# A change to a kernel

A Trainium2 kernel in raw Bass. Each change is traced through the code before it is run; then its result is given, and at the end why.

## The inputs

From the reference program:

~~~python
D_MODEL = 1024
BATCH = 1
SEQ = 512
DEPTH = 2
HEAD_DIM = 64
FOURIER_WIDTH = D_MODEL // 4
FOURIER_CH = HEAD_DIM
N_FOURIER_GROUPS = FOURIER_WIDTH // FOURIER_CH
ATTN_WIDTH = D_MODEL // 2
N_Q_HEADS = ATTN_WIDTH // HEAD_DIM
N_KV_HEADS = 2
KV_WIDTH = N_KV_HEADS * HEAD_DIM
MEM_WIDTH = D_MODEL // 4
N_MEM_HEADS = MEM_WIDTH // HEAD_DIM
N_MEM = 256
MIX_WIDTH = FOURIER_WIDTH + ATTN_WIDTH + MEM_WIDTH
IN_WIDTH = FOURIER_WIDTH + ATTN_WIDTH + 2 * KV_WIDTH + MEM_WIDTH
WINDOW = 128
BLOCK = 128
ROPE_THETA = 10000.0
D_FF = -(-8 * D_MODEL // (3 * 256)) * 256
EPS = 1e-6
NEG_INF = -1e30
D_FF_2 = 2816
NORM_EPS = 1e-6
LRU_WIDTH = 512
LRU_HEADS = 8
LRU_HEAD_DIM = LRU_WIDTH // LRU_HEADS
LRU_CONV_WIDTH = 4
LRU_C = 8.0
MLA_HEADS = 8
QK_NOPE_DIM = 64
QK_ROPE_DIM = 32
V_HEAD_DIM = 64
Q_LORA_RANK = 384
KV_LORA_RANK = 256
Q_BLOCK = 128
CONV_CH = 512
CONV_WIDTH = 31
N_BRANCH = 3
IN_A = 2 * LRU_WIDTH
IN_B = Q_LORA_RANK + KV_LORA_RANK + QK_ROPE_DIM
def setup_inputs(seed=0):
    out = dict(first_inputs(seed))
    for name, value in second_inputs(seed + 1).items():
        if name != "x":
            out[name + "_2"] = value
    return out
def setup_inputs(seed=0):
    import zlib
    import numpy as np
    out = dict(_drawn_inputs(seed))
    spreads = {}
    factors = {'sink': 8.0,
     'ffn1_norm_2': 8.0,
     'mix_norm_2': 4.463,
     'lru_conv_b_2': 2.886,
     'lru_b_gate_2': 25.369,
     'q_norm_2': 8.0,
     'kv_norm_2': 8.0,
     'conv_dw_b_2': 20.977,
     'conv_ln_g_2': 64.0,
     'conv_ln_b_2': 64.0,
     'conv_b_out_2': 47.665,
     'ffn2_norm_2': 8.0,
     'final_norm_2': 21.48,
     'b_in_2': 2.826}
    for name, (base, spread) in spreads.items():
        noise = np.random.default_rng([zlib.crc32(name.encode()), seed]).standard_normal(out[name].shape)
        drawn = base * np.exp(spread * noise) if base else spread * noise
        out[name] = __import__('jax').numpy.asarray(drawn.astype(out[name].dtype))
    for name, factor in factors.items():
        out[name] = (out[name] * factor).astype(out[name].dtype)
    return out
~~~

## The kernel

This version passes the check below. Parts that the changes do not touch are left out, as marked.

~~~python
from contextlib import ExitStack
import numpy as np
import concourse.bass as bass
from concourse import mybir
F32 = mybir.dt.float32
F32R = mybir.dt.float32r
I32 = mybir.dt.int32
ALU = mybir.AluOpType
ACT = mybir.ActivationFunctionType
P = 128
DEPTH = 2
SEQ = 512
# ... lines 13 to 18 left out
HEAD = 64
# ... lines 20 to 26 left out
MLA_HEADS = 8
QK = 96
PE_DIM = 32
# ... lines 30 to 32 left out
IN_C = IN_B + Q_RANK + KV_RANK + PE_DIM
# ... lines 34 to 43 left out
PARAM_ROWS = [
    ("g_pre_mix", 8), ("g_mem", 8), ("g_grp", 8), ("g_post_mix", 8), ("g_pre_ffn", 8),
    ("g_post_ffn", 8), ("ffn1_norm", 8), ("mix_norm", 8), ("b_a", 8), ("b_b", 5), ("b_kpe", 1),
# ... lines 47 to 52 left out
    at, columns = 0, {}
# ... lines 54 to 58 left out
    at = -(-at // P) * P
    columns["dw_w"] = (at, P)
    return columns, at // P + DEPTH
def rope_frequencies():
    half1 = HEAD // 2
    f1 = np.exp(np.float32(-np.log(10000.0)) * np.arange(half1, dtype=np.float32) * np.float32(2.0 / HEAD))
# ... lines 65 to 71 stand in the diff
    for r in range(n):
        base, j = r - r % (2 * half), r % (2 * half)
        if j < half:
            m[base + j + half, r] = -1.0
        else:
            m[base + j - half, r] = 1.0
    return m
CONSTS = {}
def constants():
    parts = []
    def add(name, a):
        wide = np.zeros((P, a.shape[1]), np.float32)
        wide[:a.shape[0]] = a
        CONSTS[name] = (sum(p.shape[1] for p in parts), a.shape[1])
        parts.append(wide)
    i = np.arange(P)
# ... lines 88 to 94 stand in the diff
    rot = rotate_half(P, HEAD // 2)
    add("rot_q", rot)
    for j in range(2):
        dup = np.zeros((P, P), np.float32)
        dup[HEAD * j + i % HEAD, i] = 1.0
        add(f"dup{j}", dup)
        add(f"rot_k{j}", dup @ rot)
    n = np.arange(HEAD)
    ang = 2 * np.pi * ((n[:, None] * n[None, :]) % HEAD) / HEAD
    for name, m in (("dft_cos", np.cos(ang) / 8.0), ("dft_sin", -np.sin(ang) / 8.0)):
        add(name, np.kron(np.eye(2), m).astype(np.float32))
    return np.ascontiguousarray(np.concatenate(parts, axis=1).astype(np.float32))
def sequence_dft():
    n = np.arange(SEQ // 2)
    k = np.concatenate([np.arange(0, SEQ, 2), np.arange(1, SEQ, 2)])
    ang = 2 * np.pi * ((n[:, None] * k[None, :]) % SEQ) / SEQ
    return np.ascontiguousarray(
        (np.stack([np.cos(ang), np.sin(ang)], axis=1) / np.sqrt(SEQ)).astype(np.float32))
class Tally:
    wrong = []
    carrier = None
    def __init__(self, eng_name):
        self.eng_name = eng_name
        self.n, self.turn, self.per_turn = {}, None, {}
        self.unit = self.split = self.group = 0
    def apart(self, eng):
        if self.turn is not None:
            eng.sem_inc(self.carrier, 1)
    def one(self, name, by=1):
        self.n[name] = self.n.get(name, 0) + by
        return by
    def now(self, name):
        value = self.n.get(name, 0)
        if self.turn is not None and self.per_turn.get(name, 0):
            value = self.turn * self.per_turn[name] + value
        return value
    def next(self, name, by=1):
        self.one(name, by)
        return self.now(name)
    def turns(self, eng, first, end, per_turn, label):
        start = dict(self.n)
        eng.sem_inc(self.carrier, 1)
        with eng.Fori(first, end) as turn:
            self.per_turn = per_turn
            self.turn = turn
# ... lines 140 to 142 left out
            yield turn
# ... lines 144 to 151 left out
            self.turn = None
# ... lines 153 to 175 left out
def two_blocks(nc, t, out):
# ... lines 177 to 179 left out
    def place(name, shape, dt=F32, at=None):
# ... lines 181 to 184 left out
        return nc.alloc_sbuf_tensor_at(name, shape, dt, offset=offset)
    KB = 1024
    ident = place("ident", [P, P])
    ones = place("ones", [P, P])
    rot_pe = place("rot_pe", [P, P])
# ... lines 190 to 204 left out
    cosT = place("cosT", [P, SEQ])
    sinT = place("sinT", [P, SEQ])
    X = place("X", [P, 4, SEQ])
# ... lines 208 to 224 left out
    REGION_B = top[0]
# ... lines 226 to 259 left out
        at = {"S1": 2 * slot, "S4": 2 * slot + 1, "A22": 4}[name]
# ... lines 261 to 265 left out
        at = ("S1", "S4").index(name)
# ... lines 267 to 284 left out
    def in_b(name, shape, dt=F32):
        at = b1[0]
        b1[0] += 4 * int(np.prod(shape[1:]))
        assert b1[0] <= top[0]
        return place(name, shape, dt, at=at)
# ... lines 290 to 317 left out
    REGION_T = b1[0]
# ... lines 319 to 326 left out
    craw = place("craw", [P, 6, SEQ], at=REGION_B + 32 * KB)
# ... lines 328 to 331 left out
    q_head = place("q_head", [P, MLA_HEADS, SEQ], at=REGION_T)
    kv_head = place("kv_head", [P, MLA_HEADS, SEQ], at=REGION_T + 16 * KB)
    v_head = place("v_head", [P, TC, MLA_HEADS * HEAD], at=REGION_T + 32 * KB)
# ... lines 335 to 339 left out
    def window_quads(q, k, v):
        quads = []
        for kv in range(2):
            for b in range(TC):
                first, end = max(b - 1, 0), min(b + 2, TC)
                rows = []
                for r in range(4):
                    half, chunk = (r // 2) * HEAD, 2 * kv + r % 2
                    rows.append((q[half:half + HEAD, chunk, b * P:(b + 1) * P],
                                 k[half:half + HEAD, kv, first * P:end * P]))
                vs = [[v[:, j, kv * HEAD:(kv + 1) * HEAD]] * 2 for j in range(first, end)]
# ... lines 351 to 354 left out
    def memory_quads(q, k, v):
        quads = []
        for pair in range(MEM_HEADS // 2):
            for c in range(2):
                rows = []
                for r in range(4):
                    half, b = (r // 2) * HEAD, 2 * c + r % 2
                    rows.append((q[half:half + HEAD, pair, b * P:(b + 1) * P], k[half:half + HEAD, pair, :]))
                vs = [[v[:, j, h * HEAD:(h + 1) * HEAD] for h in (2 * pair, 2 * pair + 1)] for j in range(MEM // P)]
# ... lines 364 to 369 left out
    with stack:
        G = [stack.enter_context(nc.psum_tensor(f"products{i}", [P, 2, SEQ], F32)) for i in range(2)]
        B4, B5, B6, B7 = (stack.enter_context(nc.psum_tensor(f"small{i}", [P, SEQ], F32)) for i in range(4))
        sems = {}
        def sem(name):
            sems[name] = stack.enter_context(nc.semaphore(name))
            return sems[name]
# ... lines 377 to 409 left out
        mem_loaded, c1_loaded, wf_zeroed, wf_loaded, dft_loaded = (
            sem(n) for n in ("mem_loaded", "c1_loaded", "wf_zeroed", "wf_loaded", "dft_loaded"))
# ... lines 412 to 417 stand in the diff
        t_ready, pt_ready, o_ready, o_used = (sem(n) for n in ("t_ready", "pt_ready", "o_ready", "o_used"))
        fill_done, fill_read = sem("fill_done"), sem("fill_read")
        gate_zeroed, gate_loaded = sem("gate_zeroed"), sem("gate_loaded")
        branch_ready = sem("branch_ready")
        bias_done, xa_ready = sem("bias_done"), sem("xa_ready")
# ... lines 423 to 436 left out
        def col(name, l, c, last=P):
            first, step = columns[name]
            return params[0:last, l * step + first + c:l * step + first + c + 1]
        row_order = (3, 2, 1, 0)
        score_banks = [B4[:], B5[:], B6[:], B7[:]]
        fill_bank, out_bank = G[0][:, 0, :], G[0][:, 1, :]
        first_columns = G[1][:, 0, 0:n_first]
# ... lines 444 to 458 left out
        def turn_bank(n):
            return G[1][:, n % 2, :]
# ... lines 461 to 465 left out
        def mla_turn_bank(h, last=False):
            return (B4, B5)[h % 2][:] if last or h >= last_heads else turn_bank(h)
        mla_out = [G[0][:, 0, :], G[0][:, 1, :]]
# ... lines 469 to 477 left out
        def token_banks(p):
            return ([G[p][:, 0, :], G[p][:, 1, :], G[1 - p][:, 0, :], G[1 - p][:, 1, :]], [B4[:], B5[:], B6[:], B7[:]])
# ... lines 480 to 482 left out
        def z_bank(pair):
            return G[pair][:, 0, 0:HALF]
        def y_bank(pair):
            return G[pair][:, 1, 0:HALF]
        def w_bank(pair):
            return (B4, B5)[pair][:, 0:HALF]
# ... lines 489 to 501 left out
        def _(sp):
# ... lines 503 to 523 left out
            def head_unit(w, l, first, heads, width, nk):
# ... lines 525 to 529 left out
                for part in (slice(0, HEAD), slice(HEAD, width)):
                    n = heads * (part.stop - part.start)
                    for k in range(nk):
                        sp.dma_start(raw[:, s, at + k * n:at + (k + 1) * n].rearrange("p (h e) -> p h e", h=heads),
                                     src[:, k, first:first + heads, part]).then_inc(raw_loaded[s], 16)
# ... lines 535 to 604 left out
        def _(pe):
# ... lines 606 to 661 left out
            def by_tokens(hi, lo, halves, before, last_stage=False):
# ... lines 663 to 690 left out
                def turn(i, t):
# ... lines 692 to 812 left out
            def latent_attention(first_heads, other_heads, later_queries):
# ... lines 814 to 820 left out
                def turn(h, blocks, last=False):
# ... lines 822 to 828 left out
                def product(pair, blocks):
# ... lines 830 to 947 left out
            for l in range(DEPTH):
# ... lines 949 to 961 left out
                beside = sums_beside()
# ... lines 963 to 970 left out
                def keys(j):
                    for bank, name in ((B4, f"dup{j}"), (B5, f"rot_k{j}")):
                        if j:
                            pe.wait_ge(rot_used, c.next("rot_used"))
                        pe.matmul(bank[:], c1[name][:], zkv[:, 0, :], start=True, stop=True).then_inc(rot_ready, 1)
# ... lines 976 to 998 left out
                def rotated_queries(first):
                    pe.wait_ge(read_out[spare], c.next(f"read_out{spare}"))
                    for i in range(2):
                        pe.matmul(G[spare][:, i, :], c1["rot_q"][:], qT[:, first + i, :],
                                  start=True, stop=True).then_inc(rot_ready, 1)
# ... lines 1004 to 1009 left out
                pe.wait_ge(rot_used, c.next("rot_used", 2))
# ... lines 1011 to 1076 left out
                def score(i):
# ... lines 1078 to 1080 left out
                    if i == 0:
                        pe.wait_ge(rope_ready, c.next("rope_ready", 4))
                    if i == TC:
                        pe.wait_ge(rope_ready, c.next("rope_ready", 2))
# ... lines 1085 to 1090 left out
                for i in range(len(quads) + 1):
                    if i <= ahead_from:
                        score(i)
                    if i:
                        qd = quads[i - 1]
                        blocks = qd["n"] // P
                        def turn(j):
# ... lines 1098 to 1101 left out
                        def product(j):
# ... lines 1103 to 1130 left out
                def before(u, n, t, k):
                    if (u, n, t) == (0, 2, 0):
                        spread_groups(mix_totals[1:2], (B5[:],))
# ... lines 1134 to 1143 left out
            for l in range(DEPTH):
# ... lines 1145 to 1155 left out
                def recurrence_gates(i):
# ... lines 1157 to 1159 left out
                    for j in range(2):
                        pe.matmul((B4, B5, B6, B7)[i % 2 * 2 + j][:], gate_w[:, i, j, :], xa[:, i, :],
# ... lines 1162 to 1170 left out
                wide_n = P + PE_DIM
                piece([(P, [(k * wide_n, a_hi[:, k, :], a_lo[:, k, :]) for k in range(DC)])])
                piece([(QK, [(k * wide_n + HEAD, a_hi[:, k, :], a_lo[:, k, :]) for k in range(DC)])])
# ... lines 1174 to 1178 left out
                piece(full_two_parts, tell=max(sum(RANKS, ())),
                      hooks={(0, 2): rank_sums, (1, 5): lambda: spread_groups(totals, (B4[:], B5[:]))})
                pe.wait_ge(al_ready, c.next("al_ready", 2))
                def heads_piece(blocks, copied=False):
# ... lines 1183 to 1186 left out
                    for b, terms in enumerate(blocks):
                        for k, (still, moving) in enumerate(terms):
                            for q, (i, j) in enumerate(((0, 0), (0, 1), (1, 0))):
                                mm = pe.matmul(G[pair][:, b, :], still[i], moving[j],
# ... lines 1191 to 1195 left out
                def head_columns(k, width, heads, part):
# ... lines 1197 to 1200 left out
                    return [w[:, s, at + heads.start * size:at + heads.stop * size] for w in (w_hi, w_lo)]
                take_unit()
                keys, values = slice(0, HEAD), slice(HEAD, P)
                for g in range(2):
                    heads_piece([[(both(3 + k, slice((2 * g + b) * P, (2 * g + b + 1) * P)),
                                   head_columns(k, P, slice(0, MLA_HEADS), values)) for k in range(2)] for b in range(2)])
# ... lines 1207 to 1238 stand in the diff
                pe.wait_ge(branch_ready, c.next("branch_ready", LC))
                def eight(at):
                    return (P, [(at + k * P, a_hi[:, k, :], a_lo[:, k, :]) for k in range(DC)])
                def four(at, width, hi, lo):
                    return (P, [(at + k * width, hi[:, k, :], lo[:, k, :]) for k in range(LC)])
                for j in range(DC // 2):
                    for b in range(2):
# ... lines 1246 to 1249 left out
                        if (j, b) == (DC // 2 - 1, 0):
                            pe.wait_ge(conv_done, c.next("conv_done"))
                            for i in range(LC):
                                mm = pe.matmul(B4[:], ones[:], conv[:, i, :], start=i == 0, stop=i == LC - 1)
                            mm.then_inc(mean_ready, 1)
                    take_unit()
                    for b in range(2):
                        piece([four(b * P, 2 * P, ya_hi, ya_lo), four(UNIT // 2 + b * P, 2 * P, yb_hi, yb_lo)])
                        if (j, b) == (DC // 2 - 1, 0):
                            sum_groups([conv_squares[0]], columns=B5[:])
# ... lines 1260 to 1284 left out
        def _(act):
# ... lines 1286 to 1318 left out
            def highs_of_x(gain, l, fresh=True):
                for i in range(DC):
# ... lines 1321 to 1323 left out
                    act.activation(a_hi[:, i, :], xT[:, i, :], ACT.Copy, scale=col(gain, l, i)).then_inc(ah_ready, 1)
            def operand_and_squares(gain, l):
                split_hi()
                for i in range(DC):
                    act.wait_ge(x_ready, c.next("x_ready"))
                    c.apart(act)
                    act.activation(a_hi[:, i, :], xT[:, i, :], ACT.Copy, scale=col(gain, l, i)).then_inc(ah_ready, 1)
# ... lines 1331 to 1338 left out
            def high_and_square(chunks, gain):
                group_read()
                c.apart(act)
                for i in chunks if gain else ():
                    c.apart(act)
                    act.activation(a_hi[:, i, :], xT[:, i, :], ACT.Copy, scale=col(*gain, i)).then_inc(ah_ready, 1)
# ... lines 1345 to 1349 left out
            def seven():
# ... lines 1351 to 1382 left out
                for i in range(N_PLAIN):
# ... lines 1384 to 1403 left out
                    else:
# ... lines 1405 to 1409 left out
                        act.activation(X[:, 2:4, :], G[p][:], ACT.Copy).then_inc(read_out[p], c.one(f"read_out{p}"))
# ... lines 1411 to 1533 left out
            def latent_attention(leave, left):
                def exponentials(i, rows):
                    for r in rows if i < MLA_HEADS else ():
                        if r == row_order[0]:
                            act.wait_ge(m_ready, c.next("m_ready"))
                        tile, at = prob_of[i][:, mla_row(r)], 4 * i + r
                        e = act.activation(tile, tile, ACT.Exp, bias=stats[:, 3, at:at + 1], scale=QK ** -0.5,
                                           accum_out=stats[:, 1, at:at + 1])
                        if r == row_order[-1]:
                            e.then_inc(e_ready, 1)
                def turned(half, n, last=False):
                    act.wait_ge(t_ready, c.next("t_ready"))
                    act.activation(mla_turned[half][:, 0:n], mla_turn_bank(2 * pair + half, last)[:, 0:n],
                                   ACT.Copy).then_inc(pt_ready, 1)
                exponentials(0, row_order)
                exponentials(1, row_order)
                for pair in range(MLA_HEADS // 2):
                    b, a = 2 * pair + 2, 2 * pair + 3
                    if 2 * pair == last_heads:
                        split_hi()
                    if pair == 0:
                        turned(0, SEQ)
                        turned(1, SEQ)
                        exponentials(b, row_order)
                    else:
                        exponentials(b, (3,))
                        turned(0, SEQ)
                        exponentials(b, (2,))
                        turned(1, SEQ)
                        exponentials(b, (1, 0))
                    turned(0, SEQ - P)
                    turned(1, SEQ - P)
                    if pair == 0:
                        left(LEFT_CHUNKS[:3])
                    else:
                        leave()
                    before_last = 2 * pair + 2 == last_heads
                    exponentials(a, (3,) if before_last else (3, 2))
                    turned(0, SEQ - P, before_last)
                    turned(1, SEQ - P, before_last)
                    exponentials(a, (2, 1, 0) if before_last else (1, 0))
                    if pair == 0:
                        left(LEFT_CHUNKS[3:])
                leave()
# ... lines 1578 to 1591 left out
            for i in range(FIRST_CHUNKS):
                act.wait_ge(turned, i + 1)
                act.activation(xT[:, i, :], (B4, B5, B6, B7)[i][:], ACT.Copy).then_inc(xt_first, 1)
# ... lines 1595 to 1597 left out
            for i in range(DC):
# ... lines 1599 to 1604 left out
                act.activation(a_hi[:, i, :], xT[:, i, :], ACT.Copy, scale=col("g_pre_mix", 0, i)).then_inc(ah_ready, 1)
            c.one("x_ready", DC)
            for l in range(DEPTH):
                if l == 0:
# ... lines 1609 to 1612 left out
                    act.activation(params[:, P:n_param_tiles * P], B4[:, 0:(n_param_tiles - 1) * P], ACT.Copy).then_inc(turn_copied, 1)
# ... lines 1614 to 1625 left out
                for i in range(DC):
                    act.activation(m_hi[:, i, :], memT[:, i, :], ACT.Copy, scale=col("g_mem", l, i)).then_inc(ah_ready, 1)
# ... lines 1628 to 1710 left out
            for l in range(DEPTH):
                ffn("ffn1_norm", l, False, between=(positions, lambda: sine(sinT, 3), lambda: sine(cosT, 0), softplus), next_gain=("mix_norm", l), early=l > 0)
                def conv_gate(j):
                    group_read()
                    c.apart(act)
                    act.activation(X[:, 3, :], X[:, 3, :], ACT.Sigmoid, bias=col("b_c", l, LC + j)).then_inc(bias_done, 1)
# ... lines 1717 to 1719 left out
                for j in range(4):
# ... lines 1721 to 1723 left out
                    for b in range(2):
                        i = 2 * j + b
                        dst = lru_in[:, i, :] if j < 2 else gelu[:, i - LC, :]
                        act.activation(dst, X[:, 2 + b, :], ACT.Identity if j < 2 else ACT.Gelu_apprx_tanh,
                                       bias=col("b_a", l, i)).then_inc(bias_done, 1)
                for i in range(LC):
                    for j, name in enumerate(("b_r", "b_i")):
                        act.wait_ge(gates_ready, c.next("gates_ready"))
                        c.apart(act)
                        act.activation(sig[:, i, j, :], (B4, B5, B6, B7)[i % 2 * 2 + j][:], ACT.Sigmoid,
                                       bias=col(name, l, i)).then_inc(sig_ready, 1)
# ... lines 1735 to 1757 left out
                for j in range(4):
# ... lines 1759 to 1765 left out
                    if j < 2:
                        for b in range(2):
                            act.activation(craw[:, 2 * j + b, :], X[:, 2 + b, :], ACT.Identity,
                                           bias=col("b_b", l, 2 * j + b)).then_inc(bias_done, 1)
                    elif j == 2:
# ... lines 1771 to 1777 stand in the diff
                    if j == 1:
                        for i in range(LC):
                            high_of_lru(i)
                        act.wait_ge(branch_ready, c.next("branch_ready", LC))
                    if j in (1, 2):
                        act.wait_ge(bias_done, c.now("bias_done"))
                        c.apart(act)
                        for i in (0, 1, 2, 3) if j == 1 else (4,):
                            act.activation(rank_squares[i], craw[:, i, :], ACT.Square).then_inc(sq_ready, 1)
                act.wait_ge(chunks_read, c.next("chunks_read"))
                for i in sum(RANKS, ()):
                    act.wait_ge(src_ready, c.next("src_ready"))
                    act.activation(a_hi[:, i, :], craw[:, i, :], ACT.Copy).then_inc(ah_ready, 1)
                act.wait_ge(piece_done, c.next("piece_done"))
                split_hi(6)
                def even_heads(tile, first):
# ... lines 1794 to 1796 left out
                    act.activation(tile[0:HEAD, first:first + 4:2, :], G[p][0:HEAD, :, :], ACT.Copy).then_inc(even_read, 1)
                def whole_piece(dst, blocks, done=None):
# ... lines 1799 to 1801 left out
                    copied = act.activation(dst, G[p][:, 0:blocks, :], ACT.Copy)
# ... lines 1803 to 1809 left out
                c.one("bias_done")
# ... lines 1811 to 1815 left out
                for u in range(2):
                    whole_piece(X[:, u:u + 1, :], 1, pe_copied)
                    even_heads(q_head, 4 * u)
# ... lines 1819 to 1821 left out
                def leave():
# ... lines 1823 to 1825 left out
                def left(chunks):
                    for chunk in chunks:
                        act.activation(a_hi[:, chunk, :], xT[:, chunk, :], ACT.Copy,
                                       scale=col("mix_norm", l, chunk)).then_inc(ah_ready, 1)
                latent_attention(leave, left)
                other_group()
                def gate(x, bias):
                    group_read()
                    c.apart(act)
                    for b in range(2):
                        g = act.activation(X[:, x + b, :], X[:, x + b, :], ACT.Sigmoid, bias=col("b_g", l, bias[b]))
# ... lines 1837 to 1854 left out
                for j in range(0, DC // 2, 2):
                    for half in range(2):
                        unit_done()
                        gate(2 * half, (2 * (j + half) + 2 * DC, 2 * (j + half) + 1 + 2 * DC))
                        if j == 0 and half == 0:
                            for i in range(LC):
                                act.wait_ge(ln_ready, c.next("ln_ready"))
                                c.apart(act)
                                act.activation(conv[:, i, :], conv[:, i, :], ACT.Silu, bias=col("ln_b", l, i),
                                               scale=col("ln_g", l, i)).then_inc(act_step, c.one("act_step"))
# ... lines 1865 to 1877 left out
        def _(dve):
            c = Tally("vector")
            def settled():
                dve.wait_ge(dve_step, c.now("dve_step"))
            def stepped(ins):
                ins.then_inc(dve_step, c.one("dve_step"))
# ... lines 1884 to 2016 left out
                def add(i, half):
                    dst = out_tok[:, i, half * SEQ:(half + 1) * SEQ]
                    dve.scalar_tensor_tensor(dst, (first, second)[half][i], scale, dst, ALU.mult, ALU.add).then_inc(
                        x_added, c.one("x_added"))
# ... lines 2021 to 2240 left out
            def ffn(gain, l, post, scale, between=None, early=False, next_gain=None, squares=True, last=False):
# ... lines 2242 to 2254 left out
                for i in range(2):
                    for j in range(2):
# ... lines 2257 to 2265 left out
                        p = group()
                        x2 = xT[:, bass.ds(i * 4 + 2 * j, 2), :]
                        taken(dve.scalar_tensor_tensor(x2, G[p][:], scale, x2, ALU.mult, ALU.add), p)
# ... lines 2269 to 2275 stand in the diff
                        n = (r + 1) * P
                        dve.wait_ge(s_ready, c.next("s_ready"))
                        c.apart(dve)
# ... lines 2279 to 2282 left out
                        if r == row_order[-1]:
                            dve.wait_ge(row_read, c.now("row_read"))
                            dve.tensor_scalar(stats[:, 3, four], stats[:, 0, four], -QK ** -0.5, None,
                                              ALU.mult).then_inc(m_ready, 1)
                def scale(h):
                    if h < MLA_HEADS:
# ... lines 2289 to 2294 left out
                            tile = prob_of[h][:, mla_row(r)]
                            scaled_row = dve.tensor_scalar(tile, tile, stats[:, 2, 4 * h + r:4 * h + r + 1], None, ALU.mult)
# ... lines 2297 to 2308 stand in the diff
                        dve.wait_ge(t_ready, c.next("t_ready", 6))
                    if 2 * pair == last_heads:
                        split_lo()
                    maxima(a, (3,))
                    gap(pair)
                    maxima(a, (2,))
                    scale(2 * pair + 2)
# ... lines 2316 to 2323 stand in the diff
                    scale(a)
                leave(pair)
# ... lines 2326 to 2334 left out
            def rope_turns(tile=X):
                two_pi = 2 * np.pi
                c1_, rest = 6.28125, two_pi - 6.28125
                c2_ = float(np.round(rest * 2 ** 19) / 2 ** 19)
                c3_ = float(np.round((rest - c2_) * 2 ** 30) / 2 ** 30)
                c4_ = float(rest - c2_ - c3_)
# ... lines 2341 to 2355 left out
            def rope_angle_of_cosine(tile=X):
# ... lines 2357 to 2359 left out
                dve.tensor_scalar(tile[:, 0, :], tile[:, 2, :], float(np.pi / 2), None, ALU.add).then_inc(angle, c.one("angle"))
# ... lines 2361 to 2406 left out
            for i in range(FIRST_CHUNKS, DC):
                dve.wait_ge(turned, i + 2)
                dve.tensor_copy(xT[:, i, :], (B4, B5, B6, B7)[i % 4][:]).then_inc(xt_copied, 1)
# ... lines 2410 to 2412 left out
            for l in range(DEPTH):
# ... lines 2414 to 2440 left out
                def keys(j):
                    dve.wait_ge(rope_ready, c.now("rope_ready"))
                    dve.wait_ge(rot_ready, c.next("rot_ready", 2))
                    dve.tensor_tensor(kT[:, j, :], B4[:], cosT[:], ALU.mult).then_inc(rot_used, c.one("rot_used"))
                    dve.tensor_tensor(X[:, 2, :], B5[:], sinT[:], ALU.mult).then_inc(rot_used, c.one("rot_used"))
                    dve.wait_ge(rot_used, c.now("rot_used"))
                    dve.tensor_tensor(kT[:, j, :], kT[:, j, :], X[:, 2, :], ALU.add).then_inc(rope_ready, c.one("rope_ready"))
                def queries(banks, first, done, between=None):
                    dve.wait_ge(rope_ready, c.now("rope_ready"))
                    dve.wait_ge(rot_ready, c.next("rot_ready", 2))
# ... lines 2451 to 2460 left out
                    for i in range(2):
                        if i and between:
                            between()
                        dve.tensor_tensor(qT[:, first + i, :], qT[:, first + i, :], X[:, 2 + i, :],
                                          ALU.add).then_inc(rope_ready, c.one("rope_ready"))
# ... lines 2466 to 2610 left out
            for l in range(DEPTH):
# ... lines 2612 to 2668 left out
                def conv_gated(j):
                    dve.wait_ge(bias_done, c.next("bias_done"))
                    stepped(dve.scalar_tensor_tensor(glu[:, j, :], X[:, 2, :], col("b_c", l, j), X[:, 3, :],
# ... lines 2672 to 2678 left out
                for j in range(4):
# ... lines 2680 to 2683 left out
                    dve.wait_ge(bias_done, c.next("bias_done", 2))
# ... lines 2685 to 2696 left out
                for j in range(4):
# ... lines 2698 to 2703 left out
                    else:
                        taken(dve.tensor_tensor(X[0:QK, 2, :], G[p][0:QK, 0, :], rs[0:QK, :], ALU.mult), p)
# ... lines 2706 to 2711 left out
                    dve.wait_ge(bias_done, c.next("bias_done", 2 if j < 2 else 1))
# ... lines 2713 to 2722 left out
                for bank, chunks, (gain, less) in zip((B4, B5), RANKS, (("kv_norm", 3), ("q_norm", 0))):
                    dve.wait_ge(sum_ready, c.next("sum_ready"))
                    for i in chunks:
                        dve.scalar_tensor_tensor(craw[:, i, :], craw[:, i, :], col(gain, l, i - less), bank[:],
# ... lines 2727 to 2733 left out
                    for i in chunks:
                        low_of(a_lo[:, i, :], craw[:, i, :], a_hi[:, i, :], "al_ready")
# ... lines 2736 to 2739 left out
                def odd_heads(tile, first):
                    piece()
                    p = group()
                    taken(dve.tensor_copy(tile[0:HEAD, first + 1:first + 4:2, :], G[p][HEAD:P, :, :]), p)
                for _ in range(2):
                    piece()
                    c.one(f"read_out{group()}")
# ... lines 2747 to 2773 stand in the diff
                    dve.wait_ge(pe_copied, c.next("pe_copied"))
                    taken(dve.memset(tiny[:, 1, :], 0.0), p)
                    odd_heads(q_head, 4 * u)
# ... lines 2777 to 2793 stand in the diff
                    if i == 1:
                        lows_of_x(4, "mix_norm", l)
                    low_of(yb_lo[:, i, :], mla_out[i % 2], yb_hi[:, i, :], "o_used")
                    if i == 0:
                        lows_of_x(2, "mix_norm", l)
                    if i == 1:
                        conv_taps(2)
# ... lines 2801 to 2812 stand in the diff
                    dve.wait_ge(mean_ready, c.next("mean_ready"))
                    dve.wait_ge(conv_done, c.now("conv_done"))
                    c.apart(dve)
                    for i in range(LC):
                        less = dve.scalar_tensor_tensor(conv[:, i, :], B4[:], -1.0 / LRU, conv[:, i, :], ALU.mult, ALU.add)
                    less.then_inc(centred, c.one("centred"))
                for j in range(DC // 2):
# ... lines 2820 to 2828 left out
                    for b in range(2):
# ... lines 2830 to 2834 left out
                        taken(dve.tensor_tensor(gates, gates, G[p][:], ALU.mult), p)
# ... lines 2836 to 2841 left out
                        if (j, b) == (DC // 2 - 1, 0):
                            group_roots(*every, columns=B5[:])
                    settled()
                for j in range(0, DC // 2, 2):
# ... lines 2846 to 2858 left out
                    for half in range(2):
# ... lines 2860 to 2864 left out
                        for b in range(2):
                            done = dve.scalar_tensor_tensor(gates[:, b, :], G[p][:, b, :], col("conv_b_out", l, two.start + b),
# ... lines 2867 to 2878 left out
                for j in range(4):
# ... lines 2880 to 2882 left out
                    taken(dve.tensor_tensor(x2, x2, G[p][:], ALU.add), p)
# ... lines 2884 to 2889 left out
        def _(pool):
# ... lines 2891 to 2909 left out
            for name, tile in (("rot_pe", rot_pe), ("causal", causal)):
# ... lines 2911 to 2916 left out
            for l in range(DEPTH):
# ... lines 2918 to 2927 left out
                for half in range(2):
                    pool.dma_start(wf[half * HEAD:(half + 1) * HEAD, :, half * HEAD:(half + 1) * HEAD],
# ... lines 2930 to 2942 left out
            for l in range(DEPTH):
# ... lines 2944 to 2950 left out
                for half in range(2):
                    for i in range(2):
                        pool.dma_start(
                            gate_w[half * HEAD:(half + 1) * HEAD, :, i, half * HEAD:(half + 1) * HEAD],
                            t["lru_w_gate_2"][bass.ds(l, 1), half::2, :, i * HEAD:(i + 1) * HEAD].rearrange("o j c e -> c (o j) e"),
# ... lines 2956 to 2964 stand in the diff
    if Tally.wrong:
        raise ValueError(sorted({w[:3] for w in Tally.wrong}))
def row_copies(t, rows, columns):
# ... lines 2968 to 2975 left out
    for name, n in counts.items():
# ... lines 2977 to 2988 left out
        for l in range(DEPTH):
# ... lines 2990 to 2993 left out
            elif name == "b_kpe":
                dst = dst[:, 0:QK]
                src = t["b_in_2"][l:l + 1, IN_C - QK:IN_C]
            elif name in ("b_r", "b_i"):
                half = HEAD * (name == "b_i")
                dst = dst.rearrange("c (t e) -> c t e", t=2)
                src = t["lru_b_gate_2"][l, :, half:half + HEAD].rearrange("(c t) e -> c t e", t=2)
# ... lines 3001 to 3011 left out
def kernel(**inputs):
# ... lines 3013 to 3016 left out
    for name in _INS:
        arrays[f"in_{name}"] = np.ascontiguousarray(inputs[name])
# ... lines 3019 to 3026 left out
~~~

## The check

Each version is built for the chip and then run in the instruction-level simulator with its race detector on. The run must end, and the outputs must be finite and agree with the reference within bounds. A version can fail by a data race, a semaphore race, a deadlock, NaN or inf, wrong values, a read of memory that it has not written, or a refusal by the build. The simulator fills memory that was never written with NaN and refuses most reads of bytes that still belong to an earlier tile. The race detector takes semaphore waits and drains, with what follows from them, as order. Queue order serves between TensorE's matmuls and transposes, except in the row-tile case below; on another engine it does not order a compute instruction's write after an earlier compute instruction's read, whatever the distance. It also counts as data races, when nothing orders them, two engines on one PSUM bank and 32-partition quadrant, reads included; two matmuls from different row tiles of one tiling mode into one bank and quadrant; and two Pool instructions in which different Q7 cores both read or both write the same 16 partitions, the cores being counted from each operand's start partition. A wait on an engine's compute instruction covers its earlier compute instructions. Most reads of SBUF or PSUM bytes last written under another tensor's name are refused, padding included.

## Change 1, to the kernel above

~~~diff
--- before.py
+++ after.py
@@ -65,7 +65,7 @@
     f2 = np.float32(10000.0) ** (-np.arange(0, PE_DIM, 2, dtype=np.float32) / np.float32(PE_DIM))
     out = np.zeros((P, 2), np.float32)
     out[:, 0] = np.tile(f1.astype(np.float32), P // half1)
-    out[:, 1] = np.tile(f2.astype(np.float32), 2 * P // PE_DIM)
+    out[:, 1] = np.tile(np.concatenate([-f2, f2]).astype(np.float32), P // PE_DIM)
     return out
 def rotate_half(n, half):
     m = np.zeros((n, n), np.float32)
@@ -88,7 +88,7 @@
     add("ident", np.eye(P, dtype=np.float32))
     causal = np.where(i[None, :] <= i[:, None], 0.0, MASKED)
     add("causal", np.concatenate([np.zeros((P, 3 * P)), causal], axis=1))
-    add("rot_pe", rotate_half(P, PE_DIM // 2))
+    add("rot_pe", np.abs(rotate_half(P, PE_DIM // 2)))
     add("freq", rope_frequencies())
     before = np.where(i[None, :] >= i[:, None], 0.0, MASKED)
     add("window", np.concatenate([before, np.zeros((P, P)), causal], axis=1))
@@ -412,6 +412,8 @@
         rot_ready, rot_used, rope_ready = sem("rot_ready"), sem("rot_used"), sem("rope_ready")
         swap_ready, swap_copied = sem("swap_ready"), sem("swap_copied")
         even_read, pe_copied = sem("even_read"), sem("pe_copied")
+        key_biased, key_swapped, q_pe_swapped = sem("key_biased"), sem("key_swapped"), sem("q_pe_swapped")
+        q_pe_turned, q_pe_landed = sem("q_pe_turned"), [sem(f"q_pe_landed{j}") for j in range(2)]
         four_ready, four_copied = sem("four_ready"), sem("four_copied")
         row_read, chunks_read = sem("row_read"), sem("chunks_read")
         s_ready, m_ready, e_ready, p_ready = (sem(n) for n in ("s_ready", "m_ready", "e_ready", "p_ready"))
@@ -1207,32 +1209,31 @@
                 for g in range(2):
                     heads_piece([[(head_columns(k, P, slice(4 * g + 2 * b, 4 * g + 2 * b + 2), keys), both(3 + k))
                                   for k in range(2)] for b in range(2)])
-                pe.matmul(B5[0:QK, :], rot_pe[0:QK, 0:QK], craw[0:QK, 5, :], start=True, stop=True).then_inc(rot_ready, 1)
                 pe.wait_ge(al_ready, c.next("al_ready", 3))
-                def rotated(u, beside):
-                    pe.wait_ge(pe_copied, c.next("pe_copied"))
-                    pe.matmul((B4[:], G[beside][:, 1, :])[u], rot_pe[:], X[:, u, :], start=True, stop=True).then_inc(rot_ready, 1)
+                def rotated():
+                    pe.wait_ge(pe_copied, c.next("pe_copied", 2) - 1)
+                    pe.matmul(B4[:], rot_pe[:], X[:, 0, :], start=True, stop=True).then_inc(rot_ready, 1)
                 for u in range(2):
                     take_unit()
                     if u == 0:
                         pe.wait_ge(even_read, c.next("even_read"))
-                    turned_in = c.group % 2
                     heads_piece([[(head_columns(k, QK, slice(0, 4), slice(HEAD, QK)), both(k)) for k in range(3)]],
                                 copied=u == 1)
                     pe.wait_ge(even_read, c.next("even_read"))
                     heads_piece([[(head_columns(k, QK, slice(2 * b, 2 * b + 2), keys), both(k)) for k in range(3)]
                                  for b in range(2)])
-                    rotated(u, turned_in)
+                    if u == 0:
+                        rotated()
                 def first_heads():
-                    pe.wait_ge(rot_used, c.next("rot_used", 2))
+                    pe.wait_ge(rot_used, c.next("rot_used"))
                     pe.wait_ge(rope_ready, c.next("rope_ready", MLA_HEADS // 2))
                     pe.wait_ge(keys_landed, c.next("keys_landed", 16))
                 def other_heads():
                     pe.wait_ge(even_read, c.next("even_read"))
                     all_read_out()
-                    pe.wait_ge(rot_used, c.next("rot_used"))
                 def later_queries(heads):
-                    pe.wait_ge(rope_ready, c.next("rope_ready", heads))
+                    rest = int(heads > 1)
+                    pe.wait_ge(q_pe_landed[rest], c.next(f"q_pe_landed{rest}", 16 * heads))
                 last_pair = latent_attention(first_heads, other_heads, later_queries)
                 other_group()
                 pe.wait_ge(al_ready, c.next("al_ready", len(LEFT_CHUNKS)))
@@ -1771,7 +1772,9 @@
                         act.activation(craw[:, 4, :], X[:, 2, :], ACT.Identity, bias=col("b_b", l, 4)).then_inc(bias_done, 1)
                     else:
                         act.activation(craw[0:QK, 5, :], X[0:QK, 2, :], ACT.Identity,
-                                       bias=col("b_kpe", l, 0, QK)).then_inc(bias_done, 1)
+                                       bias=col("b_kpe", l, 0, QK)).then_inc(key_biased, 1)
+                        act.wait_ge(key_biased, c.next("key_biased"))
+                        act.sem_inc(bias_done, 1)
                     if j == 0:
                         c.one("bias_done", 2 + 8 + 1)
                     c.one("bias_done", 2 if j < 2 else 1)
@@ -2269,7 +2272,7 @@
                 for p in range(2):
                     dve.wait_ge(read_out[p], c.now(f"read_out{p}"))
                 low_and_square((DC - 2, DC - 1), next_gain)
-            def latent_attention(leave, beside, gap, first_other, rest_of_other, last_queries):
+            def latent_attention(leave, beside, gap, turned_second):
                 def maxima(i, rows):
                     four = slice(4 * i, 4 * i + 4)
                     for r in rows if i < MLA_HEADS else ():
@@ -2297,12 +2300,11 @@
                         scaled_row.then_inc(p_ready, c.one("p_ready"))
                 maxima(0, row_order)
                 maxima(1, row_order)
-                first_other()
+                turned_second()
                 scale(0)
                 maxima(2, (3,))
                 scale(1)
                 maxima(2, (2, 1, 0))
-                rest_of_other()
                 for pair in range(MLA_HEADS // 2):
                     a, b = 2 * pair + 3, 2 * pair + 4
                     if pair:
@@ -2316,8 +2318,6 @@
                     maxima(a, (1, 0))
                     if pair:
                         leave(pair - 1)
-                    else:
-                        last_queries()
                     maxima(b, (3,))
                     beside(pair)
                     maxima(b, (2, 1, 0))
@@ -2747,27 +2747,30 @@
                 odd_heads(kv_head, 0)
                 odd_heads(kv_head, 4)
                 turn = slice(HEAD, QK)
-                dve.wait_ge(rot_ready, c.next("rot_ready"))
-                dve.tensor_tensor(X[turn, 2, :], B5[turn, :], sinT[turn, :], ALU.mult).then_inc(rot_used, c.one("rot_used"))
+                dve.wait_ge(key_swapped, c.next("key_swapped", 32))
+                stepped(dve.tensor_tensor(X[turn, 2, :], craw[QK:P, 5, :], sinT[QK:P, :], ALU.mult))
                 stepped(dve.tensor_tensor(craw[turn, 5, :], craw[turn, 5, :], cosT[turn, :], ALU.mult))
                 settled()
-                dve.wait_ge(rot_used, c.now("rot_used"))
                 dve.tensor_tensor(craw[turn, 5, :], craw[turn, 5, :], X[turn, 2, :], ALU.add).then_inc(
                     keys_turned, c.one("keys_turned"))
                 split_lo(6)
                 dve.wait_ge(keys_turned, c.now("keys_turned"))
-                def turned_products(u, product):
+                def turned_first():
                     dve.wait_ge(rot_ready, c.next("rot_ready"))
-                    dve.tensor_tensor(X[:, 2 - 2 * u, :], product, sinT[:], ALU.mult).then_inc(rot_used, c.one("rot_used"))
-                def turned_plain(u):
-                    stepped(dve.tensor_tensor(X[:, u, :], X[:, u, :], cosT[:], ALU.mult))
+                    dve.tensor_tensor(X[:, 2, :], B4[:], sinT[:], ALU.mult).then_inc(rot_used, c.one("rot_used"))
+                    stepped(dve.tensor_tensor(X[:, 0, :], X[:, 0, :], cosT[:], ALU.mult))
                     settled()
                     dve.wait_ge(rot_used, c.now("rot_used"))
-                def turned_queries(u, heads):
-                    for j in heads:
+                    for j in range(4):
                         rows_j = slice(j * PE_DIM, (j + 1) * PE_DIM)
-                        dve.tensor_tensor(q_head[turn, 4 * u + j, :], X[rows_j, u, :], X[rows_j, 2 - 2 * u, :],
+                        dve.tensor_tensor(q_head[turn, j, :], X[rows_j, 0, :], X[rows_j, 2, :],
                                           ALU.add).then_inc(rope_ready, c.one("rope_ready"))
+                def turned_second():
+                    dve.wait_ge(q_pe_swapped, c.next("q_pe_swapped", 16 * 8))
+                    stepped(dve.tensor_tensor(X[:, 3, :], X[:, 3, :], sinT[:], ALU.mult))
+                    stepped(dve.tensor_tensor(X[:, 1, :], X[:, 1, :], cosT[:], ALU.mult))
+                    settled()
+                    dve.tensor_tensor(X[:, 1, :], X[:, 1, :], X[:, 3, :], ALU.add).then_inc(q_pe_turned, 1)
                 def queries_out(u):
                     piece()
                     p = group()
@@ -2777,17 +2780,10 @@
                     return p
                 conv_taps(2)
                 queries_out(0)
-                turned_products(0, B4[:])
-                turned_plain(0)
-                turned_queries(0, range(4))
+                turned_first()
                 split_lo()
-                beside_turned = queries_out(1)
-                def first_other():
-                    dve.wait_ge(rope_ready, c.now("rope_ready"))
-                    turned_products(1, G[beside_turned][:, 1, :])
-                def rest_of_other():
-                    turned_plain(1)
-                    turned_queries(1, range(1))
+                queries_out(1)
+                dve.wait_ge(rope_ready, c.now("rope_ready"))
                 def leave(i):
                     if i == 0:
                         dve.wait_ge(ah_ready, c.now("ah_ready") + 4)
@@ -2801,12 +2797,9 @@
                 def gap(pair):
                     for chunk in {1: (0, 1), 2: (3,)}.get(pair, ()):
                         lows_of_x(chunk, "mix_norm", l)
-                def last_queries():
-                    turned_queries(1, range(1, 4))
-                    dve.wait_ge(rope_ready, c.now("rope_ready"))
                 def beside(pair):
                     conv_taps(MLA_TAPS[pair])
-                latent_attention(leave, beside, gap, first_other, rest_of_other, last_queries)
+                latent_attention(leave, beside, gap, turned_second)
                 other_group()
                 every = ((tuple(range(LC)),), conv_squares)
                 def centre():
@@ -2956,9 +2949,20 @@
                         ).then_inc(gate_loaded, 16)
                 c.one("piece_done", 80 - 16)
                 inverse_roots(TC, 2 * TC)
+                half = PE_DIM // 2
+                pool.wait_ge(key_biased, c.next("key_biased"))
+                for at in (0, half):
+                    pool.dma_start(craw[QK + at:QK + at + half, 5, :], craw[QK - half - at:QK - at, 5, :]).then_inc(key_swapped, 16)
                 pool.wait_ge(keys_turned, c.next("keys_turned"))
                 pool.dma_start(kv_head[HEAD:QK, :, :],
                                craw[HEAD:QK, 5, :].unsqueeze(1).broadcast_to([PE_DIM, MLA_HEADS, SEQ])).then_inc(keys_landed, 16)
+                pool.wait_ge(pe_copied, c.next("pe_copied", 2))
+                for at in range(0, P, half):
+                    other = at ^ half
+                    pool.dma_start(X[at:at + half, 3, :], X[other:other + half, 1, :]).then_inc(q_pe_swapped, 16)
+                pool.wait_ge(q_pe_turned, c.next("q_pe_turned"))
+                for j in range(4):
+                    pool.dma_start(q_head[HEAD:QK, 4 + j, :], X[j * PE_DIM:(j + 1) * PE_DIM, 1, :]).then_inc(q_pe_landed[min(j, 1)], 16)
                 inverse_roots(TC, TC)
                 token_sums()
             token_roots()
~~~

### Trace

1. Diff, hunk by hunk.
 - `rope_frequencies`: column 1 becomes `[-f2, f2]` tiled 4 times.
 - `constants`: `rot_pe` becomes an absolute-value swap matrix.
 - Semaphores: `key_biased`, `key_swapped`, `q_pe_swapped`, `q_pe_turned`, and `q_pe_landed0` and `1`.
 - PE: the B5 key matmul goes. `rotated` runs for u=0 only, into B4. The `rot_used` waits shrink, and `later_queries` waits on `q_pe_landed`.
 - ACT: the key bias increments `key_biased`; ACT waits on it, then does `sem_inc(bias_done)`.
 - DVE `latent_attention`: three callbacks become `turned_second`.
 - DVE key and queries: sine products come from `craw[96:128,5]`, B4, and `X[:,3]`.
 - Pool: 2 key DMAs, 8 query swap DMAs, 4 DMAs into `q_head[64:96,4+j]`.

2. Arithmetic of the sign move. `rotate_half` gives out[r] = -x[r+16] for j<16 and +x[r-16] otherwise. The absolute matrix gives the plain swap, and sinT now holds -sin on rows 0..15 of each 32 and +sin on 16..31. The product is equal, and cos is even. Shapes: 32 values tiled P//32=4 times give 128, as `out[:,1]` needs. Column 0 and `rot_q` (block one) are untouched. Does the range reduction accept negative angles? `rope_turns` splits 2π into constants; its rounding line is left out. Rounding to nearest would be symmetric; this stays unsettled.

3. Key bias. ACT writes `craw[0:QK,5,:]`, `.then_inc(key_biased, 1)`, waits 1 (layer 0) or 2 (layer 1), then `act.sem_inc(bias_done, 1)`. A sequencer increment alone would not signal completion, but the wait in front supplies it. `bias_done` still rises by one, and the ACT tally line `c.one("bias_done", 2 if j < 2 else 1)` is unchanged. DVE therefore still learns that X[:,2] was read and craw written. Earlier ACT increments of `bias_done` are complete by that wait, so none can arrive out of order.

4. Key swap on Pool. It waits `key_biased`>=1. For at=0, rows 96..111 receive rows 80..95; for at=16, rows 112..127 receive rows 64..79. That is the swap. Destination rows 96..127 of chunk 5 were not written as craw in the printed code. Could an earlier tenant of those bytes still be in use? ACT's write of the same columns, rows 0..95, already had to follow it, and Pool follows ACT. DVE waits 32 for both DMAs, the full total, so both have landed.

5. DVE key. `X[turn,2] = craw[QK:P,5]*sinT[QK:P]`: both inputs start at partition 96, one quadrant; output at 64. sinT rows 96..127 repeat rows 64..95. Next `craw[turn,5]` is overwritten by the cosine product; the DMA read of those rows is covered by `key_swapped`. `settled()` precedes the add, so both products are visible. The add increments `keys_turned`, which Pool and DVE wait for.

6. Removed `rot_ready` wait on the key. It also told DVE that earlier PE work had ended. `odd_heads(kv_head, 4)` calls `piece()` just before, which covers the last key piece. B5 is next written by scores, after `al_ready` 3, which follows DVE's q-rank reads of B5.

7. First queries. PE waits `c.next("pe_copied", 2) - 1`: 1 in layer 0, 3 in layer 1. ACT increments once per u, so the u=0 copy is met. DVE waits 1, 2, then 3, 4; Pool waits 2, then 4. Does `heads_piece(..., copied=u == 1)` use the tally of `pe_copied`, which is now already 2? Its lines are left out; its name fits a skipped readout wait, and the printed code shows no such use.

8. `rot_ready` and `rot_used` in block two: PE increments one, DVE expects one; DVE increments `rot_used` once, PE waits one in `first_heads`. `rope_ready` gets four, PE waits MLA_HEADS//2 = 4. The former further four and `other_heads`' one are removed on both sides. In `turned_first`, X[:,2] is overwritten after `keys_turned`, so the key add has read it; X[:,0] is overwritten after `rot_ready`, so PE has read it. `settled()` and `rot_used` close the read-after-writes before the four adds.

9. Second queries. Pool waits both `pe_copied`, then 8 DMAs: at=0 takes rows 16..31, at=16 takes 0..15, at=112 takes 96..111. X[:,3] is a new scratch place. Its earlier users include conv gating and the j=0,1 rank biases: ACT's accesses come before its `pe_copied` copies, and DVE's, the reads in `conv_gated` too, come before its `keys_turned` increment, for which Pool has waited. DVE waits 16*8=128 (256 in layer 1). It then multiplies X[:,3] and X[:,1], `settled()`, and adds into X[:,1], `q_pe_turned` 1. The in-place write of X[:,1] follows the DMAs' reads through that wait. Inputs all start at partition 0.

10. Landing. Pool waits `q_pe_turned`; j=0 goes to sem 0 (16), j=1..3 to sem 1 (48). `later_queries(1)` expects 16 on sem 0, `later_queries(3)` expects 48 on sem 1. The old DVE batches `range(1)` and `range(1, 4)` fit those two calls; the call lines are left out. The Trainium skill warns that two in-flight DMAs sharing a semaphore can satisfy a partial count; here each semaphore is waited on for its whole batch, and layer 1's DMAs start long after layer 0's wait. X[:,1] is overwritten by later gates only after DVE has seen scores of heads that PE issued after those waits.

11. Can waits form a cycle? Pool's `q_pe_turned` needs DVE maxima of heads 0 and 1, which need PE `first_heads`: `rot_used`, `rope_ready`, `keys_landed`, all issued earlier by Pool and DVE. Heads 4..7 come after. Could `inverse_roots(TC, 2 * TC)` in front of `key_biased` depend on DVE work after the key? Its body is left out; it previously stood before the `keys_turned` wait, so it was already needed before keys landed, though this does not fully exclude a dependence on the DVE stretch after the key. Pool's following `inverse_roots` and `token_sums` are delayed until about head 2's scores; their consumers appear to lie after attention.

12. Operand legality: the DMAs touch SBUF only, F32 to F32, partitions in dim 0, one contiguous row each, plain copies from GpSimd. PSUM input appears once in `B4*sinT`. Reads stay under the name that wrote them.

13. Weighing: no fault follows from printed lines. The riskiest new access is the DMA pair into `craw[96:128,5]` and X[:,3]; `dve.wait_ge(key_swapped, c.next("key_swapped", 32))` and the 128 wait close them. Remaining doubt rests on unseen lines (negative-angle reduction, `copied`, `inverse_roots`). The forecast is that the version passes.

Verdict before the run: it passes the check (chance of passing: 77 in 100).

### Result

The version failed with a data race.

~~~text
RaceCondition: Single-core race (core 0)
WRITE(mla_prob3_76) without proper synchronization with prior op READ(X_67) that updates q_pe_landed1 to 16, but this WRITE only waited on q_pe_landed1 >= 0. The prior op is SDMA packets on SWDGE queue 0 (qPoolDynamic) engines 0,1,2,3,4,5,6,7,8,9,10,11,12,13,14,15 (#56 on engine 0).
Prior Instruction I-33927 :  PL DMACopy out=[dt.float32@q_head_142_set+264704:[[4096, 32], [1, 512]]] in=[dt.float32@X_67_set+66048:[[2048, 32], [1, 512]]] queue=qPoolDynamic mode=Copy oob_is_err=True cce_op=AluOpType.bypass single_packet=False ant_dge_precooked=False  update:S[q_pe_landed1]+=16
Current Instruction I-30109 : DVE TENSOR_TENSOR_REDUCE_ADD_MAX wait:S[s_ready]>=65 out=[dt.float32@mla_prob3_76_set+768:[[1280, 128], [1, 512]], dt.float32@stats_55_set+19:[[128, 128], [1, 1]]] in=[dt.float32@small3_set:[[512, 128], [1, 512]], dt.float32@causal_52_set:[[512, 128], [1, 512]], -300000000000000000000000000000000000000, 1] isa_opcode=174 verify=True op_name=TENSOR_TENSOR_REDUCE_ADD_MAX rd1_en=True subdim=0 shape=CustomDveShape.TTSS imm2=0.0 row=1 perf_max=0 stateful=False 
~~~

## Trying a fix

The prior access is the Pool DMA for `j` = 1: 66048 = 32 * 2048 + 512, so it reads `X[32:64, 1, :]` and raises `q_pe_landed1` to 16. The current access is DVE's masked maximum for stats column 19 = 4 * 4 + 3, head 4, row 3. It writes `mla_prob3`, which shares bytes with `X`. Formerly DVE itself read `X[:, 1, :]` in `last_queries()`, before `maxima(b, (3,))`. The change moved those reads to Pool DMAs and deleted that call. Head 4's scores can follow `q_pe_landed0` alone, so `s_ready` says nothing of `j` = 1 to 3; DVE waits on `q_pe_landed1` nowhere. DVE needs the full 48 per layer before head 4's first row. Waiting at the removed call's place keeps heads 4 to 7's DMAs.

~~~diff
--- before.py
+++ after.py
@@ -2319,4 +2319,6 @@
                     if pair:
                         leave(pair - 1)
+                    else:
+                        dve.wait_ge(q_pe_landed[1], c.next("q_pe_landed1", 16 * 3))
                     maxima(b, (3,))
                     beside(pair)
~~~

The wait counts all three DMAs, 48 and then 96, so no source row of `X[:, 1, :]` is still being read when head 4's row is written; `j` = 0 comes through PE's wait before head 4's scores. No cycle arises: Pool needs only `q_pe_turned`, raised earlier by DVE. Layer 1's increments follow this wait. The run got past heads 0 to 3, so their tiles seem clear of `X`. What remains is a hidden fault later, in left-out lines or layer 1. Chance of passing: 83 in 100.

The patched version passed the check.

The run confirms the wait as a cure; the patched version was not run on a chip. It gives up the overlap of head 4's first row with the last three landing DMAs. That PE waits on `q_pe_landed0` before head 4's scores, on which leaving out a DVE wait for `j` = 0 rests, was inferred, since the call lines are left out; the patched run reported no race there.

## Why change 1 failed

The deciding rule is the check's: an engine's write needs a wait or an explicit drain that covers a DMA's earlier read of the same bytes, and a wait on an earlier batch of DMAs says nothing of a later one. Before the change DVE read X itself in `last_queries()`, then ran `dve.wait_ge(rope_ready, c.now("rope_ready"))`. A chip could be harmed too: the Trainium skill's architecture page calls unsynchronised access to the same memory a real hazard, and a late DMA would carry scores into `q_head`.

The trace in hindsight. Step 10 went wrong: "X[:,1] is overwritten by later gates only after DVE has seen scores of heads that PE issued after those waits." It took the gates for the next writer of X without checking. It also treated PE's two waits as one, although the message shows that DVE's wait for head 4's row 3 scores brought no order after `q_pe_landed1`, so those scores did not follow `later_queries(3)`.

Step 8 counted the removed `rope_ready` increments and PE waits, but left out the removed DVE wait in `last_queries`. That printed wait was the clue. DVE waited on its own increments right before `maxima(b, (3,))`, while PE had its own wait for `q_head`. What remained to protect was X, the operand of those adds. The moved `dve.wait_ge(rope_ready, c.now("rope_ready"))` covers only the first four heads.

Step 13 named the wrong riskiest access: the swap DMAs into X were closed, but three of the landing DMAs out of X were not. The trace named no second fault, and the patched version showed none.

To carry over. When reads move from a compute engine to DMAs, take each removed self-wait, ask which buffer's reuse it guarded, and check that the engine that next writes those bytes is ordered after every one of the DMAs, by its own wait or through another engine's, not only after the first batch.
